# A change to a kernel

A Trainium2 kernel in raw Bass. Each change is traced through the code before it is run; then its result is given, and at the end why.

## The inputs

From the reference program:

~~~python
D_MODEL = 1024
BATCH = 1
SEQ = 512
DEPTH = 2
CHUNK = 64
N_META = 16
N_MIXERS = 2
D_FF = 4 * D_MODEL
EPS = 1e-6
M_HEADS = 8
M_DQK = D_MODEL // (2 * M_HEADS)
M_DV = D_MODEL // M_HEADS
M_QK = M_HEADS * M_DQK
M_V = M_HEADS * M_DV
M_IN = 2 * M_QK + 2 * M_V + 2 * M_HEADS
M_CHUNK = 64
A_HEADS = 8
A_DH = D_MODEL // (2 * A_HEADS)
A_DV = 2 * A_DH
Q_BLOCK = 128
SUBLN_EPS = 1e-5
N_MLSTM = (DEPTH + 1) // 2
N_DIFF = DEPTH // 2
kernel_name = "hybrid_mlstm_diffattn_stream_encoder"
_drawn_inputs = setup_inputs
def setup_inputs(seed: int = 0) -> dict:
    key = jax.random.key(seed)
    ks = jax.random.split(key, 16)
    nrm = jax.random.normal
    f32 = jnp.float32
    x = nrm(ks[0], (BATCH, SEQ, D_MODEL), f32)
    meta_tokens = nrm(ks[1], (N_META, D_MODEL), f32)
    norm_gains = 1.0 + 0.02 * nrm(ks[2], (DEPTH, 2, D_MODEL), f32)
    mlstm_w_in = nrm(ks[3], (N_MLSTM, D_MODEL, M_IN), f32) * D_MODEL ** -0.5
    ig_bias = 0.1 * nrm(ks[4], (N_MLSTM, M_HEADS), f32)
    fg_bias = jnp.linspace(3.0, 6.0, M_HEADS, dtype=f32)[None, :] + 0.1 * nrm(ks[5], (N_MLSTM, M_HEADS), f32)
    mlstm_b_gate = jnp.concatenate([ig_bias, fg_bias], axis=-1)
    mlstm_head_gain = 1.0 + 0.02 * nrm(ks[6], (N_MLSTM, M_V), f32)
    mlstm_w_out = nrm(ks[7], (N_MLSTM, M_V, D_MODEL), f32) * M_V ** -0.5
    diff_w_in = nrm(ks[8], (N_DIFF, D_MODEL, 3 * D_MODEL), f32) * D_MODEL ** -0.5
    diff_lambda = 0.1 * nrm(ks[9], (N_DIFF, 4, A_DH), f32)
    diff_head_gain = 1.0 + 0.02 * nrm(ks[10], (N_DIFF, A_HEADS * A_DV), f32)
    diff_w_out = nrm(ks[11], (N_DIFF, A_HEADS * A_DV, D_MODEL), f32) * (A_HEADS * A_DV) ** -0.5
    mlp_w_up = nrm(ks[12], (DEPTH, D_MODEL, D_FF), f32) * D_MODEL ** -0.5
    mlp_w_down = nrm(ks[13], (DEPTH, D_FF, D_MODEL), f32) * D_FF ** -0.5
    final_gain = 1.0 + 0.02 * nrm(ks[14], (D_MODEL,), f32)
    return {"x": x, "meta_tokens": meta_tokens, "norm_gains": norm_gains,
            "mlstm_w_in": mlstm_w_in, "mlstm_b_gate": mlstm_b_gate,
            "mlstm_head_gain": mlstm_head_gain, "mlstm_w_out": mlstm_w_out,
            "diff_w_in": diff_w_in, "diff_lambda": diff_lambda,
            "diff_head_gain": diff_head_gain, "diff_w_out": diff_w_out,
            "mlp_w_up": mlp_w_up, "mlp_w_down": mlp_w_down, "final_gain": final_gain}
def setup_inputs(seed=0):
    import zlib
    import numpy as np
    out = dict(_drawn_inputs(seed))
    spreads = {}
    factors = {'mlstm_head_gain': 5.08, 'diff_lambda': 8.0, 'diff_head_gain': 7.245, 'final_gain': 2.853}
    for name, (base, spread) in spreads.items():
        noise = np.random.default_rng([zlib.crc32(name.encode()), seed]).standard_normal(out[name].shape)
        drawn = base * np.exp(spread * noise) if base else spread * noise
        out[name] = __import__('jax').numpy.asarray(drawn.astype(out[name].dtype))
    for name, factor in factors.items():
        out[name] = (out[name] * factor).astype(out[name].dtype)
    return out
~~~

## The kernel

This version passes the check below. Parts that the changes do not touch are left out, as marked.

~~~python
from contextlib import ExitStack
import math
import concourse.bass as bass
from concourse import mybir
ALU = mybir.AluOpType
ACT = mybir.ActivationFunctionType
AX = mybir.AxisListType
F32 = mybir.dt.float32
F32R = mybir.dt.float32r
BF16 = mybir.dt.bfloat16
ds = bass.ds
P = 128
D = 1024
NMETA = 16
X = 512
T = NMETA + X
HALF = T // 2
CB = D // P
# ... lines 19 to 63 left out
ALL = [(0, HALF), (HALF, HALF)]
SEQ = [(NMETA, X)]
# ... lines 66 to 84 left out
def wait(eng, sem, value):
    if not isinstance(value, int) or value > 0:
        eng.wait_ge(sem, value)
# ... lines 88 to 98 left out
def program(nc, a, out):
    with ExitStack() as ctx:
        cursor = [(nc.sbuf_base + 63) // 64 * 64]
        limit = nc.sbuf_usable_end
        def place(name, shape, dt, where, end):
            size = 2 if dt == BF16 else 4
            for n in shape[1:]:
                size *= n
            size = (size + 31) // 32 * 32
            assert where[0] + size <= end, (name, where[0] + size - end)
            t = nc.alloc_sbuf_tensor_at(name, shape, dt, offset=where[0])
            where[0] += size
            return t
# ... lines 112 to 115 left out
        yh = new("yh", [P, CB, T], F32R)
        yl = new("yl", [P, CB, T], F32R)
# ... lines 118 to 125 left out
        tbuf = new("tbuf", [P, T])
        abuf_at = cursor[0]
        abuf = new("abuf", [P, T])
# ... lines 129 to 134 left out
        gains = new("gains", [P, 56])
# ... lines 136 to 138 left out
        bias_f = new("bias_f", [64, 1])
        stat = new("stat", [P, 2, 8])
        lam = new("lam", [P, 8])
        ucol = new("ucol", [P, 5, HEADS])
        arena = cursor[0]
        w0 = [arena]
        xin = place("xin", [P, 4, D], F32, w0, limit)
# ... lines 146 to 151 stand in the diff
        dmat = place("dmat", [P, DW], F32, w0, limit)
        phi, plo = (place(n, [P, DW], F32R, w0, limit) for n in ("phi", "plo"))
        dsum_at = w0[0]
        dsum = place("dsum", [P, T], F32, w0, limit)
        dsl = place("dsl", [P, T], F32R, [dsum_at], limit)
        dsh = place("dsh", [P, T], F32R, w0, limit)
        ks, qhs, qls, vh, vl, of, mbc, nmbc = (
# ... lines 159 to 162 left out
        w0 = [arena]
# ... lines 164 to 175 left out
        tb = [tbuf, place("tbuf1", [P, T], F32, w0, limit)]
        ab = [abuf, place("abuf1", [P, T], F32, w0, limit)]
# ... lines 178 to 180 left out
        w0 = [a_at]
# ... lines 182 to 188 left out
        w0 = [arena]
# ... lines 190 to 213 left out
        es = [[place("e00", [P, T], F32, w0, limit), place("e01", [P, T], F32, w0, limit)],
              [tbuf, place("e11", [P, T], F32, w0, limit)]]
        zf = place("zf", [P, X], F32, w0, limit)
        sqh1 = place("sqh1", [P, X], F32R, w0, limit)
        sql1 = place("sql1", [P, X], F32R, [abuf_at + 4 * NMETA], limit)
        hg = place("hg", [P, CB, X], F32, [y_at], y_end)
        fin = place("fin", [P, 4, D], F32, [arena], limit)
        ps = ctx.enter_context(nc.psum_tensor("ps", [P, 8, 512], F32))
        gate_rows = nc.dram_tensor("gate_rows", [2 * HEADS, T], F32).ap()
        def sem(name):
            return ctx.enter_context(nc.semaphore(name))
        def sems(names):
            return [sem(n) for n in names.split()]
        raw_in = [sem(f"raw_in{i}") for i in range(RAW)]
        mrow_in = [sem(f"mrow_in{i}") for i in range(2)]
        nrow_in = [sem(f"nrow_in{i}") for i in range(2)]
# ... lines 230 to 236 stand in the diff
        sqa_done, ah_done, a_ready = sems("sqa_done ah_done a_ready")
        m_raw = [sem(f"m_raw{i}") for i in range(RAW)]
        m_hi, m_lo, s_made, m_done, c_done, m_relu, m_evac = sems("m_hi m_lo s_made m_done c_done m_relu m_evac")
        yn_done, t_made, th_done, tl_done, y2_hi, y2_lo, t1_done = sems("yn_done t_made th_done tl_done y2_hi y2_lo t1_done")
        gate_mm, gate_dve, gate_act, u_t, ucol_rd = sems("gate_mm gate_dve gate_act u_t ucol_rd")
        sq_hi, sq_lo, sq_hi1, sq_lo1 = sems("sq_hi sq_lo sq_hi1 sq_lo1")
        p_done, ph_done, vh_done, vl_done = sems("p_done ph_done vh_done vl_done")
        stack_hi, stack_lo, v_t, dexp, dready, emn_done = sems(
            "stack_hi stack_lo v_t dexp dready emn_done")
        s_done, p_ready, pv_done, den_done, num_rd, den_sq, x_rd, ssq_done, t_rd = sems(
            "s_done p_ready pv_done den_done num_rd den_sq x_rd ssq_done t_rd")
        dsum_first, dsum_done, dsh_done, dsl_done = sems("dsum_first dsum_done dsh_done dsl_done")
        lsig, w_done, hln_done, e_done, rs_rd, z_mul, zh_rd, z_ready = sems(
# ... lines 250 to 253 left out
        qhi_done, qlo_done, khi_done, klo_done, v_t1, vt_rd1, meta_t, meta_rd = sems(
            "qhi_done qlo_done khi_done klo_done v_t1 vt_rd1 meta_t meta_rd")
        pv_done1, pv_rd1, ssq_done1, hln_done1, rs_rd1, z_mul1, zh_rd1 = sems(
# ... lines 257 to 260 left out
        rden_rd, e1_rd, attn_rd, at_t, at_rd, atl_rd = sems("rden_rd e1_rd attn_rd at_t at_rd atl_rd")
        mask_base, mask_half, mask_made, qm_done, vtl_rd1, metal_rd, vm_rd1, vm_dup, meta_dup = sems(
            "mask_base mask_half mask_made qm_done vtl_rd1 metal_rd vm_rd1 vm_dup meta_dup")
        lam_dve, lam_act = sems("lam_dve lam_act")
        hg_done, fsum, fln, frs, fmul_act, fmul_dve = sems("hg_done fsum fln frs fmul_act fmul_dve")
# ... lines 266 to 275 left out
        def tokens(t, spans):
            return halves(t) if len(spans) == 2 else t[:, NMETA:T]
        def mlp_shape(layer):
            return (0, HALF) if layer == 0 else (NMETA, X // 2)
# ... lines 280 to 304 left out
        def _(sp):
# ... lines 306 to 314 left out
            def load(slot, src, split=None):
                if split is not None:
                    sp.wait_ge(split_lo, split)
                sp.dma_start(raw[:, slot, :, :], src).then_inc(raw_in[slot], 16)
            def load_unit(slot, src, split):
                sp.wait_ge(split_lo, split)
# ... lines 321 to 324 left out
            def head0(h, split):
                for j in range(3):
                    if split is not None:
                        sp.wait_ge(split_lo, split + j)
# ... lines 329 to 375 left out
        def _(pool):
# ... lines 377 to 389 left out
            for c in range(1, CB):
                pool.wait_ge(sq_done, c + 1)
                wait(pool, acc_done, c if c > 1 else 0)
                nc.gpsimd.tensor_tensor(acc[:, :], abuf[:, :] if c == 1 else acc[:, :], (abuf, tbuf)[c % 2][:, :],
                                        ALU.add).then_inc(acc_done, 2 if c == 1 else 1)
# ... lines 395 to 401 left out
            def m_row(n, p):
                pool.dma_start(mbc[p][:, :], gate_rows[ds(n, 1), :].broadcast_to([P, T])).then_inc(mrow_in[p], 16)
            def nm_row(n, p):
                pool.dma_start(nmbc[p][:, :], gate_rows[ds(n + HEADS, 1), :].broadcast_to([P, T])).then_inc(nrow_in[p], 16)
# ... lines 406 to 425 left out
            pool.dma_start(lamv[:, :, :], a["diff_lambda"][0:1].broadcast_to([P, 4, DQK])).then_inc(lamv_in, 16)
# ... lines 427 to 434 left out
            nc.gpsimd.affine_select(out=kmask[0:64, :], in_=kmask[0:64, :], compare_op=ALU.is_ge, fill=0.0,
                                    base=-NMETA - 64, pattern=[[1, T]], channel_multiplier=-P).then_inc(mask_base, 1)
# ... lines 437 to 439 left out
            nc.gpsimd.affine_select(out=kmask[0:64, :], in_=kmask[0:64, :], compare_op=ALU.is_ge, fill=0.0,
                                    base=NMETA + P - 1, pattern=[[-1, T]], channel_multiplier=P).then_inc(mask_base, 1)
# ... lines 442 to 451 left out
            with pool.Fori(0, HEADS) as i:
                pool.wait_ge(sq_hi1, i + 1)
                nc.gpsimd.tensor_tensor(sql1[:, :], abuf[:, NMETA:T], sqh1[:, :].bitcast(F32),
                                        ALU.subtract).then_inc(sq_lo1, 1)
        @block.scalar
        def _(act):
            def copy(o, i, scale=1.0):
                return nc.scalar.activation(o, i, ACT.Copy, scale=scale)
            def split(u, k, layer):
                if k % 2 == 0:
                    o = u - (U_OUT0, U_OUT1)[layer]
                    act.wait_ge(raw_in[k // 2], 32 * layer + 16 + 16 * (o == 6) if k == 2 else 16 * layer + 16)
                wait(act, unit_done, u - RING + 1)
                copy(wh[:, k, :, :], raw[:, k // 2, :, P * (k % 2):P * (k % 2) + P]).then_inc(split_hi, 1)
            def split_unit(u, j, layer, head):
                act.wait_ge(unit_in[j], head * 16 + (CAME[layer][j] + 1) * 16)
                if layer == 0 and j == 0:
                    act.wait_ge(half_in, head * 16 + 16)
                wait(act, unit_done, u - 2)
                copy(wh[:, j, :, :], raw[:, j // 2, :, P * (j % 2):P * (j % 2) + P]).then_inc(split_hi, 1)
# ... lines 472 to 480 stand in the diff
                nc.scalar.activation(tokens(rb[:, :], spans), src, ACT.Ln, bias=eps_d[:, 0:1], scale=1.0 / D).then_inc(ln_done, 1)
                act.wait_ge(ln_done, n + 1)
                nc.scalar.activation(tokens(rb[:, :], spans), tokens(rb[:, :], spans), ACT.Exp, scale=-0.5).then_inc(rb_ready, 1)
            nc.scalar.preload_act_table_set("natural_log_exp_and_others")
            act.dma_start(gain_rows[:, :], a["norm_gains"].rearrange("l n (c p) -> (l n c) p", p=P)).then_inc(gains_in, 16)
            act.dma_start(meta_in[:, :], a["meta_tokens"]).then_inc(meta_come, 16)
            for n, (name, first) in enumerate((("mlstm_head_gain", "l"), ("diff_head_gain", "l"), ("final_gain", ""))):
                src = a[name].rearrange("l (c p) -> (l c) p" if first else "(c p) -> c p", p=P)
                act.dma_start(more_rows[8 * n:8 * n + 8, :], src).then_inc(more_in, 16)
            act.wait_ge(meta_t0, 1)
            copy(h[:, :, 0:NMETA], ps[:, 7, 0:P].rearrange("p (c t) -> p c t", t=NMETA)).then_inc(hm_rd, 1)
            act.wait_ge(hm_rd, 1)
# ... lines 493 to 499 stand in the diff
            norm_factor(0, ALL, 4)
            fg = slice(FG_ROW, FG_ROW + HEADS)
            act.wait_ge(gate_dve, 2)
            nc.scalar.activation(gabs[fg, :], gx[fg, :], ACT.Abs).then_inc(gate_act, 1)
            act.wait_ge(gate_act, 1)
            nc.scalar.activation(gexp[fg, :], gabs[fg, :], ACT.Exp, scale=-1.0).then_inc(gate_act, 1)
# ... lines 506 to 518 left out
            def step0(hd, par, pair):
                n1, nxt = hd + 1, exists(hd + 1)
                first = isinstance(hd, int) and hd < 0
                if exists(hd):
                    wait(act, pv_done, hd)
                    for n, (c0, c1) in enumerate(P_CUTS):
                        act.wait_ge(p_done, hd * len(P_CUTS) + (n + 1))
                        rows = 16 if c0 == D_FULL else P
                        copy(phi[0:rows, c0:c1], dmat[0:rows, c0:c1]).then_inc(ph_done, 1)
                if nxt and not first:
                    split_unit(n1 * 3 + 2, 2, 0, n1)
                if exists(hd):
                    act.wait_ge(dsum_done, hd + 1)
                    copy(dsh[:, :], dsum[:, :]).then_inc(dsh_done, 1)
                if exists(hd):
                    act.wait_ge(evac, hd * 3 + 3)
                    wait(act, w_done, hd)
                    nc.scalar.activation(tbuf[:, :], of[par][:, :], ACT.Abs).then_inc(lsig, 1)
                    act.wait_ge(lsig, hd * 3 + 1)
                    nc.scalar.activation(tbuf[:, :], tbuf[:, :], ACT.Exp, scale=-1.0).then_inc(lsig, 1)
                    act.wait_ge(lsig, hd * 3 + 2)
                    nc.scalar.activation(tbuf[:, :], tbuf[:, :], ACT.Ln, bias=1.0).then_inc(lsig, 1)
                if nxt:
                    act.wait_ge(evac, n1 * 3 + 1)
                    wait(act, s_done, hd)
                    copy(ks[1 - par][0:64, :], qkf[64:128, :])
                    copy(qhs[1 - par][0:64, :], qkf[0:64, :])
                    copy(qhs[1 - par][64:128, :], qkf[0:64, :]).then_inc(stack_hi, 1)
                    if first:
                        act.wait_ge(u_t, 1)
                        copy(ucol[:, 0:4, :], ps[:, B_SUM, 0:32].rearrange("p (s g) -> p s g", s=4))
                        copy(ucol[0:16, 4, :], ps[0:16, B_SUM, 32:40])
                        copy(gains[:, 32:56], ps[:, B_SUM, 64:88]).then_inc(ucol_rd, 1)
                elif exists(hd):
                    act.wait_ge(unit_done, U_OUT0)
                    split(U_OUT0 + 2, 2, 0)
                    split(U_OUT0 + 3, 3, 0)
                if exists(hd):
# ... lines 557 to 559 left out
                    for b, t0, t1 in ((B_ND, 0, QSPLIT), (B_ND + 1, QSPLIT, T)):
                        copy(nf[:, t0:t1], ps[:, b, 0:t1 - t0], gains[:, ds(hd + 32, 1)])
                        last = nc.scalar.activation(abuf[:, t0:t1], ps[:, b, 0:t1 - t0], ACT.Square)
                    last.then_inc(num_rd, 1)
                    act.wait_ge(num_rd, hd + 1)
                    copy(sqh[:, :], abuf[:, :]).then_inc(sq_hi, 1)
                if nxt and not first:
                    decays(n1, par, pair)
                if exists(hd):
                    act.wait_ge(den_done, hd + 1)
                    nc.scalar.activation(acc[:, 0:QSPLIT], ps[:, B_ND, 0:QSPLIT], ACT.Square)
                    nc.scalar.activation(acc[:, QSPLIT:T], ps[:, B_ND + 1, 0:T - QSPLIT], ACT.Square).then_inc(den_sq, 1)
# ... lines 572 to 581 left out
                if nxt:
                    act.wait_ge(v_t, n1 + 1)
                    wait(act, pv_done, hd)
                    copy(vh[1 - par][:, 0:4, :], ps[:, B_ND, :].rearrange("p (s e) -> p s e", e=P))
                    copy(vh[1 - par][0:16, 4, :], ps[0:16, B_ND + 1, 0:P]).then_inc(vh_done, 1)
# ... lines 587 to 591 left out
                if exists(hd):
                    act.wait_ge(z_mul, hd + 1)
                    copy(ah[:, ds(hd, 1), :].rearrange("p o t -> p (o t)"), nf[:, :]).then_inc(zh_rd, 1)
            heads_loop(act, 1, step0, tail=0)
            def plain_hi(layer, i, m):
# ... lines 597 to 601 left out
                copy(hi[1 - i % 2][:, slots(i, m), :], raw[:, i % 2, :, P * m:P * m + P]).then_inc(m_hi, 1)
            def out_product(layer, base, n, spans):
                for k in range(8):
                    if k < 4:
                        split(base + k + 4, k, layer)
# ... lines 607 to 609 left out
                    norm_prep(n, k, spans)
            def base_h(n):
                return 8 * (n - 1)
            def mlp(layer, spans):
# ... lines 614 to 616 left out
                def form_hi(i, group):
# ... lines 618 to 620 left out
                    copy(hi[1 - i % 2][:, rows, :], lof[1 - i % 2][:, rows, :]).then_inc(m_hi, 1)
                def natural_hi(i, both):
                    act.wait_ge(m_raw[i % 2], 16 * (PAIRS // 2 * layer + i // 2 + 1))
                    act.wait_ge(m_done, items + last_use(i, "A12" if both else "A22"))
                    if both:
                        copy(hi[1 - i % 2][:, 0:8, :], raw[:, i % 2, :, 0:P]).then_inc(m_hi, 1)
                    else:
                        copy(hi[1 - i % 2][:, 24:28, :], raw[:, i % 2, 4:8, P:2 * P]).then_inc(m_hi, 1)
                def snap(i):
                    act.wait_ge(m_done, items + DONE[i, "A11"])
                    wait(act, c_done, 7 * (ranks + RANK[i] - 1) - 7 + SUMS["U2"])
                    copy(t1[:, 0:w], ps[:, bank_of(i, "A11"), 0:w]).then_inc(t1_done, 1)
# ... lines 633 to 636 left out
                def squares(i, m):
# ... lines 638 to 644 left out
                    nc.scalar.activation(ab[m][:, t0:T], tb[m][:, t0:T], ACT.Square).then_inc(sqa_done, 1)
                    nc.scalar.activation(ah[:, k, t0:T], tb[m][:, t0:T], ACT.Square).then_inc(ah_done, 1)
                def last_down(i, m):
# ... lines 648 to 651 left out
                    else:
                        wait(act, acc_done, 32 + k)
                        nc.scalar.activation(abuf[:, NMETA:T], h[:, k, NMETA:T], ACT.Square).then_inc(sq_done, 1)
                        copy(hg[:, k, :], h[:, k, NMETA:T], gains[:, 48 + k:49 + k]).then_inc(hg_done, 1)
# ... lines 656 to 660 left out
                def scaled_hi(q):
                    act.wait_ge(yn_done, 8 * layer + 8)
                    act.wait_ge(m_done, items + DONE[3, 1])
                    copy(yh[:, 2 * q:2 * q + 2, t0:T], yn[q][:, :, t0:T]).then_inc(y2_hi, 1)
                def forms_hi(n):
                    act.wait_ge(t_made, 8 * layer + 2 * n + 2)
                    f = (0, 2, 1, 3)[n]
                    copy(th[:, f, :, 0:w], tf[:, f, :, 0:w]).then_inc(th_done, 1)
# ... lines 669 to 709 left out
            out_product(0, U_OUT0, 1, ALL)
            act.wait_ge(lam_dve, 2)
            nc.scalar.activation(lam[:, 2:4], lam[:, 0:2], ACT.Exp).then_inc(lam_act, 1)
            mlp(0, ALL)
            act.wait_ge(m_done, N_DONE)
            split_unit(U_IN1 + 2, 2, 1, 0)
            norm_factor(2, ALL)
            def scores(n, i, c):
# ... lines 718 to 720 left out
                w = NMETA + P * (i + 1)
# ... lines 722 to 727 left out
            def turned(hd, n, i):
# ... lines 729 to 731 left out
                copy(ath[:, 0:i + 1, P * i:P * (i + 1)],
                     ps[:, B_TR1, 0:P * (i + 1)].rearrange("p (s t) -> p s t", t=P)).then_inc(at_rd, 1)
            def keys_hi(par, c):
                b0, b1 = 64 * c, 64 - 64 * c
                k = kf1[b0:b0 + 64, :]
                copy(khm[1 - par][c][b0:b0 + 64, :], k)
                copy(klh[1 - par][c][b1:b1 + 64, :], k).then_inc(khi_done, 1)
            def step1(hd, par, pair):
# ... lines 740 to 745 left out
                if exists(hd):
                    act.wait_ge(v_t1, hd + 1)
                    copy(vth1[par][:, :, :], ps[:, B_TR1, :].rearrange("p (s e) -> p s e", e=P)).then_inc(vt_rd1, 1)
                    copy(vmeta[par][0:16, :], ps[0:16, B_TR1 + 1, 0:P]).then_inc(vm_rd1, 1)
                    act.wait_ge(vm_rd1, hd + 1)
                    copy(vmeta[par][32:48, :], vmeta[par][0:16, :].bitcast(F32)).then_inc(vm_dup, 1)
                    if exists(n1):
                        split_unit(n1 * 3 + (U_IN1 + 2), 2, 1, n1)
                    else:
                        act.wait_ge(unit_done, U_OUT1)
                        split(U_OUT1 + 2, 2, 1)
                if exists(hd - 1):
                    act.wait_ge(meta_t, hd)
                    copy(att_meta[0:16, :], ps[0:NMETA, B_TR1, :]).then_inc(meta_rd, 1)
                    act.wait_ge(meta_rd, hd)
                    copy(att_meta[64:80, :], att_meta[0:16, :].bitcast(F32)).then_inc(meta_dup, 1)
# ... lines 762 to 764 left out
                if exists(hd - 1):
                    act.wait_ge(pv_done1, hd)
                    wait(act, z_ready, hd + (HEADS - 1))
                    copy(zf[:, :], ps[:, B_PV1, :], gains[:, ds(hd + 39, 1)])
                    nc.scalar.activation(abuf[:, NMETA:T], ps[:, B_PV1, :], ACT.Square).then_inc(pv_rd1, 1)
                    act.wait_ge(pv_rd1, hd)
                    copy(sqh1[:, :], abuf[:, NMETA:T]).then_inc(sq_hi1, 1)
                if exists(hd):
                    turned(hd, hd * 4, 0)
                if exists(n1):
                    act.wait_ge(evac, n1 * 3 + (U_IN1 + 1))
                    wait(act, sc_done[1], hd * 4)
                    for c in range(2):
                        b0 = 64 * c
                        last = copy(qst[1 - par][c][b0:b0 + 64, :], qf1[b0:b0 + 64, NMETA:T], SCORE_SCALE)
# ... lines 780 to 784 left out
                if exists(n1):
                    for c in range(2):
                        b0 = 64 * c
                        last = copy(qm[1 - par][c][b0:b0 + 64, :], qf1[b0:b0 + 64, NMETA:T], SCORE_SCALE)
                    last.then_inc(qm_done, 1)
                    split_unit(n1 * 3 + (U_IN1 + 3), 0, 1, n1 + 1)
                elif exists(hd):
                    split(U_OUT1 + 3, 3, 1)
# ... lines 793 to 801 left out
                if exists(hd - 1):
                    act.wait_ge(ssq_done1, hd)
                    nc.scalar.activation(acc[:, NMETA:T], ps[:, B_PV1, :], ACT.Ln, bias=eps_s[:, 0:1]).then_inc(hln_done1, 1)
                    act.wait_ge(hln_done1, hd)
                    nc.scalar.activation(acc[:, NMETA:T], acc[:, NMETA:T], ACT.Exp, scale=-0.5).then_inc(rs_rd1, 1)
                if exists(n1):
                    split_unit(n1 * 3 + (U_IN1 + 4), 1, 1, n1 + 1)
                if exists(hd - 1):
                    act.wait_ge(z_mul1, hd)
                    copy(ah[:, ds(hd - 1, 1), NMETA:T].rearrange("p o t -> p (o t)"), zf[:, :]).then_inc(zh_rd1, 1)
# ... lines 812 to 819 left out
            for i in range(4):
                act.wait_ge(out_t[0], i + 1)
                copy(fin[:, i, 0:X], ps[:, OUT_BANKS[i][0], :], lam[:, i:i + 1]).then_inc(fmul_act, 1)
        @block.vector
        def _(dve):
            V = nc.vector
            def split(u, k):
                dve.wait_ge(split_hi, u + 1)
                V.tensor_tensor(wl[:, k, :, :], raw[:, k // 2, :, P * (k % 2):P * (k % 2) + P],
                                wh[:, k, :, :].bitcast(F32), ALU.subtract).then_inc(split_lo, 1)
            def norm_prep(n, b, spans):
                t0 = spans[0][0]
                dve.wait_ge(yh_done, 8 * n + b + 1)
                V.scalar_tensor_tensor(yl[:, b, t0:T], h[:, b, t0:T], gains[:, 8 * n + b:8 * n + b + 1],
                                       yh[:, b, t0:T].bitcast(F32), ALU.mult, ALU.subtract).then_inc(y_ready, 1)
                dve.wait_ge(sq_done, 8 * n + b + 1)
                if b == 0:
                    V.tensor_copy(acc[:, t0:T], abuf[:, t0:T]).then_inc(acc_done, 1)
                else:
                    dve.wait_ge(acc_done, 8 * n + b)
                    V.tensor_tensor(acc[:, t0:T], acc[:, t0:T], abuf[:, t0:T], ALU.add).then_inc(acc_done, 1)
            def scaled(u, k, spans, dest, src=None):
                dve.wait_ge(unit_done, u + 1)
                V.tensor_tensor(tokens(dest, spans), src or banks(k, spans), tokens(rb[:, :], spans), ALU.mult).then_inc(evac, 1)
            dve.wait_ge(gain_t, 1)
            V.tensor_copy(gains[:, 0:32], ps[:, 6, 0:32]).then_inc(gain_rd, 1)
            def x_out(c):
# ... lines 847 to 852 stand in the diff
            V.tensor_copy(gwh[:, :, 0:HEADS], graw[:, :, 0:HEADS])
            V.tensor_copy(gwh[:, :, FG_ROW:FG_ROW + HEADS], graw[:, :, HEADS:2 * HEADS]).then_inc(gwh_done, 1)
            dve.wait_ge(gwh_done, 1)
# ... lines 856 to 869 stand in the diff
            dve.wait_ge(gate_mm, 1)
            V.tensor_tensor(halves(gx[fg, :]), ps[fg, 6:8, 0:HALF], halves(rb[fg, :]), ALU.mult).then_inc(gate_dve, 1)
            dve.wait_ge(gate_dve, 1)
            V.tensor_scalar(gx[fg, :], gx[fg, :], bias_f[fg, 0:1], None, ALU.add).then_inc(gate_dve, 1)
            V.tensor_tensor(halves(gi[:, :]), ps[ig, 6:8, 0:HALF], halves(rb[ig, :]), ALU.mult).then_inc(gate_dve, 1)
            dve.wait_ge(gate_dve, 3)
            V.tensor_scalar(gi[:, :], gi[:, :], bias_i[:, 0:1], None, ALU.add).then_inc(gate_dve, 1)
            dve.wait_ge(gate_act, 3)
            V.scalar_tensor_tensor(glf[ig, :], gx[fg, :], 0.0, gln[fg, :], ALU.min, ALU.subtract).then_inc(gate_dve, 1)
            dve.wait_ge(gate_dve, 5)
            dve.wait_ge(consts, 6)
            V.tensor_tensor_scan(gb[:, :], gone[ig, :], glf[ig, :], 0.0, ALU.mult, ALU.add).then_inc(gate_dve, 1)
            dve.wait_ge(gate_dve, 6)
            V.tensor_tensor(gu[:, :], gi[:, :], gb[:, :], ALU.subtract).then_inc(gate_dve, 1)
# ... lines 884 to 888 left out
            V.tensor_scalar(gnm[:, :], gnm[:, :], -1.0, NM_MAX, ALU.mult, ALU.min).then_inc(gate_dve, 1)
# ... lines 890 to 904 left out
            def step0(hd, par, pair):
                n1, nxt = hd + 1, exists(hd + 1)
                first = isinstance(hd, int) and hd < 0
                if exists(hd):
# ... lines 909 to 911 left out
                    for n, (b, w, c0) in enumerate(P_BANKS):
                        ins = V.scalar_tensor_tensor(dm[:, c0:c0 + w], ps[:, b, 0:w], SCORE_SCALE, dm[:, c0:c0 + w],
                                                     ALU.mult, ALU.mult)
                        if n in (1, 3):
                            ins.then_inc(p_done, 1)
                    V.scalar_tensor_tensor(dm[0:16, D_FULL:DW], ps[0:16, B_S0 + 3, 272:288], SCORE_SCALE,
                                           dm[0:16, D_FULL:DW], ALU.mult, ALU.mult).then_inc(p_done, 1)
                    wait(dve, pv_done, hd)
                    for n, (c0, c1) in enumerate(P_CUTS):
                        rows = 16 if c0 == D_FULL else P
                        dve.wait_ge(ph_done, hd * len(P_CUTS) + (n + 1))
                        last = V.tensor_tensor(plo[0:rows, c0:c1], dm[0:rows, c0:c1],
                                               phi[0:rows, c0:c1].bitcast(F32), ALU.subtract)
                    last.then_inc(p_ready, 1)
                    column_sums(hd)
                    if nxt:
                        scaled(n1 * 3, 0, ALL, qkf[:, :])
                        split(n1 * 3 + 2, 2)
                    dve.wait_ge(dsh_done, hd + 1)
                    V.tensor_tensor(dsl[:, :], dsum[:, :], dsh[:, :].bitcast(F32), ALU.subtract).then_inc(dsl_done, 1)
                    dve.wait_ge(lsig, hd * 3 + 3)
                    V.scalar_tensor_tensor(of[par][:, :], of[par][:, :], 0.0, tbuf[:, :], ALU.min, ALU.subtract).then_inc(w_done, 1)
                if nxt:
                    if first:
                        scaled(0, 0, ALL, qkf[:, :])
                        scaled(1, 1, ALL, vf0[:, :])
                        scaled(2, 0, ALL, of[0][:, :], ps[:, 4:6, 0:HALF])
                    dve.wait_ge(stack_hi, n1 + 1)
                    q, k = qkf[0:64, :], qkf[64:128, :]
                    V.tensor_tensor(ks[1 - par][64:128, :], k, ks[1 - par][0:64, :].bitcast(F32), ALU.subtract)
                    V.tensor_tensor(qls[1 - par][0:64, :], q, qhs[1 - par][0:64, :].bitcast(F32),
                                    ALU.subtract).then_inc(stack_lo, 1)
                if exists(hd):
                    dve.wait_ge(sq_hi, hd + 1)
                    V.tensor_tensor(sql[:, :], abuf[:, :], sqh[:, :].bitcast(F32), ALU.subtract).then_inc(sq_lo, 1)
                if nxt and not first:
                    wait(dve, v_t, n1)
                    scaled(n1 * 3 + 1, 1, ALL, vf0[:, :])
# ... lines 950 to 953 left out
                if nxt:
                    split(n1 * 3 + 3, 0)
                elif exists(hd):
                    split(U_OUT0 + 2, 2)
                    split(U_OUT0 + 3, 3)
                if exists(hd):
                    dve.wait_ge(ssq_done, hd + 1)
                    dve.wait_ge(x_rd, hd + 1)
                    V.scalar_tensor_tensor(acc[:, 0:QSPLIT], acc[:, 0:QSPLIT], EPS, ps[:, B_ND, 0:QSPLIT],
                                           ALU.mult, ALU.add)
                    V.scalar_tensor_tensor(acc[:, QSPLIT:T], acc[:, QSPLIT:T], EPS, ps[:, B_ND + 1, 0:T - QSPLIT],
                                           ALU.mult, ALU.add).then_inc(t_rd, 1)
                if nxt and not first:
                    split(n1 * 3 + 4, 1)
                if exists(hd):
                    dve.wait_ge(hln_done, hd + 1)
                    dve.wait_ge(w_done, hd + 1)
                    V.scalar_tensor_tensor(acc[:, :], acc[:, :], -0.5, of[par][:, :], ALU.mult, ALU.add).then_inc(e_done, 1)
                if nxt and not first:
                    scaled(n1 * 3 + 2, 0, ALL, of[1 - par][:, :])
                if first:
                    dve.wait_ge(ucol_rd, 1)
                    split(4, 1)
                if exists(hd):
                    dve.wait_ge(rs_rd, hd + 1)
                    V.tensor_tensor(nf[:, :], nf[:, :], acc[:, :], ALU.mult).then_inc(z_mul, 1)
                if nxt:
                    dve.wait_ge(vh_done, n1 + 1)
                    V.tensor_tensor(vl[1 - par][:, 0:4, :], ps[:, B_ND, :].rearrange("p (s e) -> p s e", e=P),
                                    vh[1 - par][:, 0:4, :].bitcast(F32), ALU.subtract)
                    V.tensor_tensor(vl[1 - par][0:16, 4, :], ps[0:16, B_ND + 1, 0:P],
                                    vh[1 - par][0:16, 4, :].bitcast(F32), ALU.subtract).then_inc(vl_done, 1)
                if exists(hd):
                    dve.wait_ge(zh_rd, hd + 1)
                    V.tensor_tensor(blk(al, hd), nf[:, :], blk(ah, hd).bitcast(F32), ALU.subtract).then_inc(z_ready, 1)
# ... lines 989 to 996 left out
            def plain_lo(layer, i, m):
                dve.wait_ge(m_hi, layer * N_READY + READY[i, m])
                V.tensor_tensor(lo[1 - i % 2][:, slots(i, m), :], raw[:, i % 2, :, P * m:P * m + P],
                                hi[1 - i % 2][:, slots(i, m), :].bitcast(F32), ALU.subtract).then_inc(m_lo, 1)
            def out_product(layer, base, n, spans):
                for k in range(8):
                    residual(base + k, k, k, spans, ready=n, src=ps[:, 2 * (k % 4):2 * (k % 4) + 2, 0:HALF] if n == 1 else None)
                    if k < 4:
                        split(base + k + 4, k)
                    elif k < 6:
                        plain_lo(layer, 0, k - 4)
                    norm_prep(n, k, spans)
            def mlp(layer, spans):
# ... lines 1010 to 1012 left out
                gain = lambda kb: gains[:, 8 * norm + kb:8 * norm + kb + 1]
                def form(i, name, after):
# ... lines 1015 to 1018 left out
                    x, y, op = {"S1": (a21, a22, ALU.add), "S3": (a11, a21, ALU.subtract),
                                "S2": (f[:, 16:20, :], a11, ALU.subtract), "S4": (a12, f[:, 8:12, :], ALU.subtract)}[name]
# ... lines 1021 to 1027 left out
                def form_lo(i, group):
# ... lines 1029 to 1031 left out
                    V.tensor_tensor(lo[1 - i % 2][:, rows, :], lof[1 - i % 2][:, rows, :],
                                    hi[1 - i % 2][:, rows, :].bitcast(F32), ALU.subtract).then_inc(m_lo, 1)
                def natural_lo(i, both):
                    dve.wait_ge(m_hi, layer * N_READY + READY[i, "A1" if both else "A22"])
                    rows, src = (slice(0, 8), raw[:, i % 2, :, 0:P]) if both else (slice(24, 28), raw[:, i % 2, 4:8, P:2 * P])
                    V.tensor_tensor(lo[1 - i % 2][:, rows, :], src, hi[1 - i % 2][:, rows, :].bitcast(F32),
                                    ALU.subtract).then_inc(m_lo, 1)
# ... lines 1039 to 1073 left out
                def act_lo(i, m):
                    b, k = block_of(i, m), 2 * (i % 8) + m
                    dve.wait_ge(ah_done, b + 1)
                    V.tensor_tensor(al[:, k, t0:T], ab[m][:, t0:T], ah[:, k, t0:T].bitcast(F32), ALU.subtract).then_inc(a_ready, 1)
                def evacuate(i, m):
                    dve.wait_ge(m_done, items + DONE[i, m])
                    src = plain_out(layer, i, m)
                    if is_up(i):
# ... lines 1082 to 1084 left out
                        V.scalar_tensor_tensor(tokens(tb[m][:, :], spans), src, 0.0, tokens(rb[:, :], spans),
                                               ALU.max, ALU.mult).then_inc(m_evac, 1)
# ... lines 1087 to 1089 left out
                    if i >= PAIRS - 4:
# ... lines 1091 to 1094 left out
                        else:
                            dve.wait_ge(sq_done, 32 + k + 1)
                            if k == 0:
                                V.tensor_copy(acc[:, NMETA:T], abuf[:, NMETA:T]).then_inc(acc_done, 1)
                            else:
                                dve.wait_ge(acc_done, 32 + k)
                                V.tensor_tensor(acc[:, NMETA:T], acc[:, NMETA:T], abuf[:, NMETA:T], ALU.add).then_inc(acc_done, 1)
                def scaled_y(b0):
# ... lines 1103 to 1105 left out
                    for b in range(b0, b0 + 4):
                        V.scalar_tensor_tensor(yn[b // 2][:, b % 2, t0:T], h[:, b, t0:T], gain(b), rb[:, t0:T],
                                               ALU.mult, ALU.mult).then_inc(yn_done, 1)
                def y_forms(n):
# ... lines 1110 to 1114 left out
                    for q in range(2):
                        top, low, o = yn[q], yn[2 + q], slice(2 * q, 2 * q + 2)
                        x, y = ((top[:, :, mid:T], top[:, :, t0:mid]), (low[:, :, mid:T], top[:, :, mid:T]),
                                (low[:, :, mid:T], tf[:, 0, o, 0:w]), (low[:, :, t0:mid], tf[:, 1, o, 0:w]))[n]
                        V.tensor_tensor(tf[:, f, o, 0:w], x, y, ALU.subtract).then_inc(t_made, 1)
                def scaled_lo(q):
                    dve.wait_ge(y2_hi, 4 * layer + q + 1)
                    V.tensor_tensor(yl[:, 2 * q:2 * q + 2, t0:T], yn[q][:, :, t0:T],
                                    yh[:, 2 * q:2 * q + 2, t0:T].bitcast(F32), ALU.subtract).then_inc(y2_lo, 1)
                def forms_lo(n):
# ... lines 1125 to 1127 left out
                    V.tensor_tensor(tl[:, f, :, 0:w], tf[:, f, :, 0:w], th[:, f, :, 0:w].bitcast(F32), ALU.subtract).then_inc(tl_done, 1)
# ... lines 1129 to 1193 left out
            V.tensor_tensor(lamv[:, 2, :], lamv[:, 2, :], lamv[:, 3, :], ALU.mult).then_inc(lam_dve, 1)
# ... lines 1195 to 1197 left out
            V.scalar_tensor_tensor(lam[:, 4:5], lam[:, 3:4], -LAMBDA_INIT, lam[:, 2:3], ALU.add, ALU.subtract).then_inc(lam_dve, 1)
            V.tensor_scalar(gains[:, 40:48], gains[:, 40:48], 1.0 - LAMBDA_INIT, None, ALU.mult).then_inc(lam_dve, 1)
# ... lines 1200 to 1216 left out
            def weights(hd, n, i):
# ... lines 1218 to 1223 left out
                V.tensor_scalar(e[1][:, 0:w], e[1][:, 0:w], stat[:, i % 2, 5:6], lam[:, 4:5], ALU.mult, ALU.mult).then_inc(e1_rd, 1)
# ... lines 1225 to 1228 left out
                V.scalar_tensor_tensor(attn[:, i, 0:w], e[0][:, 0:w], stat[:, i % 2, 4:5], e[1][:, 0:w],
                                       ALU.mult, ALU.add).then_inc(attn_rd, 1)
            def keys_lo(n1, par, c):
                dve.wait_ge(khi_done, n1 * 2 + (c + 1))
                b0 = 64 * c
                V.tensor_tensor(klh[1 - par][c][b0:b0 + 64, :], kf1[b0:b0 + 64, :],
                                khm[1 - par][c][b0:b0 + 64, :].bitcast(F32), ALU.subtract).then_inc(klo_done, 1)
            def turned_lo(n, i):
                dve.wait_ge(at_rd, n + 1)
                V.tensor_tensor(atl[:, 0:i + 1, P * i:P * (i + 1)],
                                ps[:, B_TR1, 0:P * (i + 1)].rearrange("p (s t) -> p s t", t=P),
                                ath[:, 0:i + 1, P * i:P * (i + 1)].bitcast(F32), ALU.subtract).then_inc(atl_rd, 1)
            def values_lo(hd, par):
# ... lines 1242 to 1245 left out
                V.tensor_tensor(vmeta[par][64:80, :], ps[0:16, B_TR1 + 1, 0:P],
                                vmeta[par][0:16, :].bitcast(F32), ALU.subtract).then_inc(vtl_rd1, 1)
            def meta_lo(hd):
                dve.wait_ge(meta_rd, hd + 1)
                V.tensor_tensor(att_meta[32:48, :], ps[0:NMETA, B_TR1, :],
                                att_meta[0:16, :].bitcast(F32), ALU.subtract).then_inc(metal_rd, 1)
            def step1(hd, par, pair):
# ... lines 1253 to 1285 left out
                if exists(n1):
                    keys_lo(n1, par, 0)
                    split(n1 * 3 + (U_IN1 + 3), 0)
                elif exists(hd):
                    split(U_OUT1 + 3, 3)
# ... lines 1291 to 1296 left out
                if exists(hd - 1):
                    dve.wait_ge(rs_rd1, hd)
                    V.tensor_tensor(zf[:, :], zf[:, :], acc[:, NMETA:T], ALU.mult).then_inc(z_mul1, 1)
                if exists(n1):
                    wait(dve, v_t1, n1)
                    scaled(n1 * 3 + (U_IN1 + 2), 0, ALL, vf1[:, :],
# ... lines 1303 to 1306 left out
                if exists(n1):
                    split(n1 * 3 + (U_IN1 + 4), 1)
                if exists(hd - 1):
                    dve.wait_ge(zh_rd1, hd)
                    V.tensor_tensor(blk(al, hd - 1)[:, NMETA:T], zf[:, :], blk(ah, hd - 1)[:, NMETA:T].bitcast(F32),
                                    ALU.subtract).then_inc(z_ready, 1)
# ... lines 1313 to 1316 left out
            for i in range(4):
                dve.wait_ge(out_t[1], i + 1)
                V.tensor_scalar(fin[:, i, X:D], ps[:, OUT_BANKS[i][1], :], lam[:, i:i + 1], None, ALU.mult).then_inc(fmul_dve, 1)
        @block.tensor
        def _(pe):
            mm = nc.tensor.matmul
            def blocks(u, slot, mh, ml, spans, bank, free, kb0=0, kb1=CB, block_wait=None):
# ... lines 1324 to 1326 left out
                for kb in range(kb0, kb1):
                    if block_wait is not None:
                        block_wait(kb)
                    for n, (w, m) in enumerate(((wh, mh), (wh, ml), (wl, mh))):
                        for s, (t0, w_) in enumerate(spans):
                            last = mm(ps[:, bank + s, 0:w_], w[:, slot, kb, :], m[:, kb, t0:t0 + w_],
                                      start=(kb == 0 and n == 0), stop=(kb == CB - 1 and n == 2))
# ... lines 1334 to 1340 left out
            def mean_squares(n, spans, bank=B_SUM):
                pe.wait_ge(acc_done, 8 * n + 8)
# ... lines 1343 to 1345 left out
            def y_block(n):
                return lambda kb: pe.wait_ge(y_ready, 8 * n + kb + 1)
            def z_block(layer):
                return lambda kb: pe.wait_ge(z_ready, HEADS * layer + kb + 1)
            def part0(n1, j, kb0, kb1):
# ... lines 1351 to 1354 left out
                blocks(n1 * 3 + j, j, yh, yl, ALL, bank, 0 if first else n1 * 3 + min(j, 1), kb0, kb1)
            def out_part0(k, kb0, kb1):
                if kb0 == 0 and k > 0:
                    pe.wait_ge(p_ready, HEADS)
                blocks(U_OUT0 + k, k, ah, al, ALL, 2 * k, U_OUT0, kb0, kb1, z_block(0))
# ... lines 1360 to 1370 left out
            def step0(hd, par, pair):
# ... lines 1372 to 1409 left out
                if exists(hd):
                    pe.wait_ge(den_sq, hd + 1)
                    pe.wait_ge(sq_lo, hd + 1)
                    for b, t0, t1 in ((B_ND, 0, QSPLIT), (B_ND + 1, QSPLIT, T)):
                        for m, sq in enumerate((sqh, sql)):
                            last = mm(ps[:, b, 0:t1 - t0], head_mean[:, :], sq[:, t0:t1], start=(m == 0), stop=(m == 1))
# ... lines 1416 to 1426 left out
                    pe.wait_ge(ucol_rd, 1)
                if nxt:
                    pe.wait_ge(evac, n1 * 3 + 2)
                    wait(pe, t_rd, n1)
                    for s, (t0, w) in enumerate(TILES0):
                        o = ps[:, B_ND, P * s:P * (s + 1)] if w == P else ps[0:w, B_ND + 1, 0:P]
                        last = nc.tensor.transpose(o, vf0[:, t0:t0 + w], ident[:, :])
# ... lines 1434 to 1440 stand in the diff
            pe.wait_ge(ident_made, 1)
            pe.wait_ge(gains_in, 16)
            nc.tensor.transpose(ps[:, 6, 0:32], gain_rows[:, :], ident[0:32, 0:32]).then_inc(gain_t, 1)
            pe.wait_ge(meta_come, 16)
            for c in range(CB):
                last = nc.tensor.transpose(ps[:, 7, NMETA * c:NMETA * (c + 1)], meta_in[:, P * c:P * (c + 1)],
                                           ident[0:NMETA, 0:NMETA])
            last.then_inc(meta_t0, 1)
            turn_x(0)
            turn_x(1)
            pe.wait_ge(gw_ready, 1)
# ... lines 1452 to 1460 stand in the diff
                                  start=(kb == 0 and n == 0), stop=(kb == CB - 1 and n == 2))
                if kb == CB - 1:
                    last.then_inc(gate_mm, 1)
                    mean_squares(0, ALL, 4)
                if kb >= 1:
                    part0(0, 0, kb - 1, kb)
                if kb >= 4:
                    part0(0, 1, kb - 4, kb - 3)
# ... lines 1469 to 1476 left out
            for k in range(3, 8):
                blocks(U_OUT0 + k, k % 4, ah, al, ALL, 2 * (k % 4), U_OUT0 + k - 3)
# ... lines 1479 to 1485 left out
            def mlp(layer, spans):
# ... lines 1487 to 1491 left out
                def plain(i, m):
# ... lines 1493 to 1505 left out
                    mh, ml = (yh, yl) if is_up(i) else (ah, al)
                    for kb in range(CB):
                        if (i, m) == (0, 0):
                            pe.wait_ge(y_ready, 8 * norm + kb + 1)
                        if not is_up(i) and i % 8 == 4 and m == 0:
                            pe.wait_ge(a_ready, 8 * (4 * layer + i // 8) + kb + 1)
                        for n, (x, y) in enumerate(((hi, mh), (hi, ml), (lo, mh))):
                            for s, (c0, cw) in enumerate(spans):
                                last = mm(ps[:, b + s, 0:cw], x[half][:, 20 * m + kb, :], y[:, kb, c0:c0 + cw],
                                          start=(kb == 0 and n == 0), stop=(kb == CB - 1 and n == 2))
                    last.then_inc(m_done, 1)
                def product(i, name):
# ... lines 1518 to 1538 left out
                    for kb in range(4):
                        if name in FORM:
                            mh, ml = th[:, FORM[name], kb, 0:w], tl[:, FORM[name], kb, 0:w]
                        else:
                            k, n0 = (kb if name == "A11" else 4 + kb), (mid if name == "S4" else t0)
                            mh, ml = yh[:, k, n0:n0 + w], yl[:, k, n0:n0 + w]
                        for n, (x, y) in enumerate(((hi, mh), (hi, ml), (lo, mh))):
                            last = mm(ps[:, bank, 0:w], x[1 - i % 2][:, row + kb, :], y,
                                      start=(kb == 0 and n == 0), stop=(kb == 3 and n == 2))
# ... lines 1548 to 1558 left out
            mlp(0, ALL)
            def part(n1, j, kb0, kb1, block_wait=None):
# ... lines 1561 to 1567 left out
                blocks(n1 * 3 + (U_IN1 + j), j, yh, yl, SEQ if j == 0 else ALL, bank, free, kb0, kb1, block_wait)
            def scores(n, i, par):
                w = NMETA + P * (i + 1)
                cuts = [(0, w)] if i < 3 else ALL
# ... lines 1572 to 1579 left out
            def turn(n, i):
                pe.wait_ge(attn_rd, n + 1)
                wait(pe, atl_rd, n)
                for s in range(i + 1):
                    last = nc.tensor.transpose(ps[:, B_TR1, P * s:P * (s + 1)],
                                               attn[:, i, NMETA + P * s:NMETA + P * (s + 1)], ident[:, :])
# ... lines 1586 to 1596 left out
            def turn_meta(n):
                pe.wait_ge(vtl_rd1, min(n + 2, HEADS) if isinstance(n, int) else n + 2)
                pe.wait_ge(atl_rd, n * 4 + 4)
                for i in range(4):
                    last = nc.tensor.transpose(ps[0:NMETA, B_TR1, P * i:P * (i + 1)], attn[:, i, 0:NMETA], ident[:, :])
                last.then_inc(meta_t, 1)
            def squares(n):
                pe.wait_ge(pv_rd1, n + 1)
                pe.wait_ge(sq_lo1, n + 1)
                for m, sq in enumerate((sqh1, sql1)):
                    last = mm(ps[:, B_PV1, :], head_mean[:, :], sq[:, :], start=(m == 0), stop=(m == 1))
# ... lines 1608 to 1707 left out
            pe.wait_ge(acc_done, 40)
# ... lines 1709 to 1734 left out
~~~

## The check

Each version is built for the chip and then run in the instruction-level simulator with its race detector on. The run must end, and the outputs must be finite and agree with the reference within bounds. A version can fail by a data race, a semaphore race, a deadlock, NaN or inf, wrong values, a read of memory that it has not written, or a refusal by the build. The simulator fills memory that was never written with NaN and refuses most reads of bytes that still belong to an earlier tile.

## Change 1, to the kernel above

~~~diff
--- before.py
+++ after.py
@@ -146,6 +146,7 @@
         meta_in = place("meta_in", [NMETA, D], F32, w0, limit)
         gain_rows = place("gain_rows", [32, P], F32, w0, limit)
         more_rows = place("more_rows", [24, P], F32, w0, limit)
+        ym = place("ym", [P, CB, NMETA], F32, w0, limit)
         w0 = [arena]
         qkf, vf0, nf = (place(n, [P, T], F32, w0, limit) for n in ("qkf", "vf0", "nf"))
         sqh, sql = (place(n, [P, T], F32R, w0, limit) for n in ("sqh", "sql"))
@@ -230,7 +231,7 @@
         small_in, gains_in, more_in, meta_come, lamv_in, m_sent, nm_sent, out_sent = sems("small_in gains_in more_in meta_come lamv_in m_sent nm_sent out_sent")
         ones_made, consts, ident_made, gain_t, gain_rd, gw_zero, gwh_done, gw_ready = sems(
             "ones_made consts ident_made gain_t gain_rd gw_zero gwh_done gw_ready")
-        x_t, hx_rd, meta_t0, hm_rd = sems("x_t hx_rd meta_t0 hm_rd")
+        x_t, hx_rd, meta_t0, hm_rd, ym_made, ym_hi, ym_lo = sems("x_t hx_rd meta_t0 hm_rd ym_made ym_hi ym_lo")
         split_hi, split_lo, unit_done, evac = sems("split_hi split_lo unit_done evac")
         h_ready, yh_done, y_ready, sq_done, acc_done, sum_done, ln_done, rb_ready = sems(
             "h_ready yh_done y_ready sq_done acc_done sum_done ln_done rb_ready")
@@ -472,9 +473,8 @@
             def norm_prep(n, b, spans):
                 t0 = spans[0][0]
                 copy(yh[:, b, t0:T], h[:, b, t0:T], gains[:, 8 * n + b:8 * n + b + 1]).then_inc(yh_done, 1)
-                wait(act, acc_done, 8 * n + b if n > 0 else b - 1)
-                sq = tbuf if n == 0 and b % 2 else abuf
-                nc.scalar.activation(sq[:, t0:T], h[:, b, t0:T], ACT.Square).then_inc(sq_done, 1)
+                act.wait_ge(acc_done, 8 * n + b)
+                nc.scalar.activation(abuf[:, t0:T], h[:, b, t0:T], ACT.Square).then_inc(sq_done, 1)
             def norm_factor(n, spans, bank=B_SUM):
                 act.wait_ge(sum_done, n + 1)
                 src = ps[:, bank:bank + 2, 0:HALF] if len(spans) == 2 else ps[:, bank, 0:X]
@@ -493,7 +493,12 @@
             act.wait_ge(gain_rd, 1)
             for c in range(CB):
                 act.wait_ge(hx_rd, c + 1)
-                norm_prep(0, c, ALL)
+                copy(yh[:, c, NMETA:T], h[:, c, NMETA:T], gains[:, c:c + 1]).then_inc(yh_done, 1)
+                if c == 0:
+                    act.wait_ge(ym_made, 1)
+                    copy(yh[:, :, 0:NMETA], ym[:, :, :]).then_inc(ym_hi, 1)
+                wait(act, acc_done, c - 1)
+                nc.scalar.activation((tbuf if c % 2 else abuf)[:, :], h[:, c, :], ACT.Square).then_inc(sq_done, 1)
                 if c in (0, 2):
                     split_unit(c // 2, c // 2, 0, 0)
             split_unit(2, 2, 0, 0)
@@ -847,6 +852,10 @@
                 dve.wait_ge(x_t, c + 1)
                 V.tensor_copy(h[:, c, NMETA:T], ps[:, 4 + c % 2, :]).then_inc(hx_rd, 1)
             x_out(0)
+            dve.wait_ge(hm_rd, 1)
+            V.tensor_tensor(ym[:, :, :], h[:, :, 0:NMETA],
+                            gains[:, 0:CB].rearrange("p (c o) -> p c o", o=1).broadcast_to([P, CB, NMETA]),
+                            ALU.mult).then_inc(ym_made, 1)
             x_out(1)
             dve.wait_ge(small_in, 3 * 16)
             dve.wait_ge(gw_zero, 2)
@@ -856,14 +865,20 @@
             V.tensor_tensor(gwl[:, :, 0:HEADS], graw[:, :, 0:HEADS], gwh[:, :, 0:HEADS].bitcast(F32), ALU.subtract)
             V.tensor_tensor(gwl[:, :, FG_ROW:FG_ROW + HEADS], graw[:, :, HEADS:2 * HEADS],
                             gwh[:, :, FG_ROW:FG_ROW + HEADS].bitcast(F32), ALU.subtract).then_inc(gw_ready, 1)
-            for c in range(CB):
+            dve.wait_ge(ym_hi, 1)
+            V.tensor_tensor(yl[:, :, 0:NMETA], ym[:, :, :], yh[:, :, 0:NMETA].bitcast(F32), ALU.subtract).then_inc(ym_lo, 1)
+            def low(c):
                 dve.wait_ge(yh_done, c + 1)
-                V.scalar_tensor_tensor(yl[:, c, :], h[:, c, :], gains[:, c:c + 1], yh[:, c, :].bitcast(F32),
+                V.scalar_tensor_tensor(yl[:, c, NMETA:T], ps[:, 4 + c % 2, :], gains[:, c:c + 1], yh[:, c, NMETA:T].bitcast(F32),
                                        ALU.mult, ALU.subtract).then_inc(y_ready, 1)
-                if c in (1, 3):
-                    split(c // 2, c // 2)
+            for c in range(0, CB, 2):
+                low(c)
+                low(c + 1)
+                if c in (0, 4):
+                    split(c // 4, c // 4)
                 if c + 2 < CB:
                     x_out(c + 2)
+                    x_out(c + 3)
             ig, fg = slice(0, HEADS), slice(FG_ROW, FG_ROW + HEADS)
             split(2, 2)
             dve.wait_ge(rb_ready, 1)
@@ -1434,7 +1449,7 @@
                     last.then_inc(v_t, 1)
             def turn_x(c):
                 pe.wait_ge(x_in[c // 2], 16)
-                wait(pe, hx_rd, c - 1)
+                wait(pe, y_ready, c - 1)
                 for i in range(4):
                     last = nc.tensor.transpose(ps[:, 4 + c % 2, P * i:P * (i + 1)], xin[:, i, P * c:P * (c + 1)], ident[:, :])
                 last.then_inc(x_t, 1)
@@ -1452,9 +1467,11 @@
             pe.wait_ge(gain_rd, 1)
             pe.wait_ge(hm_rd, 1)
             for kb in range(CB):
+                pe.wait_ge(y_ready, kb + 1)
                 if kb + 2 < CB:
                     turn_x(kb + 2)
-                pe.wait_ge(y_ready, kb + 1)
+                if kb == 0:
+                    pe.wait_ge(ym_lo, 1)
                 for n, (w, m) in enumerate(((gwh, yh), (gwh, yl), (gwl, yh))):
                     for s, (t0, w_) in enumerate(ALL):
                         last = mm(ps[0:40, 6 + s, 0:w_], w[:, kb, :], m[:, kb, t0:t0 + w_],
~~~

### Trace

1. Hunks in order.
 - `ym` [128, 8, 16] F32 (512 bytes per partition) is placed after `more_rows` in the first arena overlay.
 - Semaphores `ym_made`, `ym_hi`, `ym_lo` are added.
 - ACT `norm_prep` loses its n == 0 forms.
 - ACT's first loop scales only columns NMETA:T into `yh`; at c = 0 it also copies `ym` into `yh[:, :, 0:NMETA]`.
 - DVE forms `ym` from `h` and `gains` between `x_out(0)` and `x_out(1)`.
 - DVE forms the meta part of `yl`, then `low(c)` reads PSUM banks 4 and 5 instead of `h`. The loop runs in pairs, and the splits move to c = 0 and 4.
 - PE `turn_x` waits on `y_ready` instead of `hx_rd`.
 - PE's gate loop waits on `y_ready` before `turn_x(kb + 2)`, and on `ym_lo` at kb = 0.

2. Placement. The printed places give `xin` 16384 bytes, `meta_in` 4096, `gain_rows` 512 and `more_rows` 512. So `ym` covers arena bytes 21504 to 22016. The later overlay has five [P, T] tiles (10560 bytes), then `dmat`, `phi` and `plo`. The columns 528 + 400 + 272 + 144 + 16 suggest DW = 1360, which puts `ym` under `plo` from byte 21440. Is `plo` written before `ym` is dead? ACT's read ends with `ym_hi`. DVE's read ends with `ym_lo`, which PE takes before any gate matmul at kb = 0. `plo` is written only after `ph_done` in head 0, far downstream of those matmuls. That closes it for `plo`; placements in lines 159 to 213 are partly unseen.

3. PSUM reuse in `turn_x`. For c = 2, `wait(pe, y_ready, 1)` requires `low(0)` to have finished reading bank 4. Could `x_out(0)` still be reading that bank? `low(0)` waits `yh_done` 1, and ACT gives that after `hx_rd` 1, so `x_out(0)` has ended too. For c = 7 the wait is `y_ready` 6, that is `low(5)` on bank 5. For c = 0 and 1 the values are -1 and 0, so `wait` skips them. PE writes one bank while DVE reads only a bank already handed over by `x_t`, so there is no collision.

4. Deadlock, first trips.
 - PE does `turn_x(0)`, `turn_x(1)`, then waits `gw_ready`. DVE does `x_out(0)`, `ym`, `x_out(1)`, then the gate weights up to `gw_ready`.
 - ACT at c = 0 has `hx_rd` 1, increments `yh_done`, then takes `ym_made` and gives `ym_hi`. DVE then gives `ym_lo` and goes to `low(0)` and `low(1)`.
 - PE at kb = 0 gets `y_ready` 1 and does `turn_x(2)`; at kb = 1 it gets `y_ready` 2 and does `turn_x(3)` before `part0(0, 0, 0, 1)`.
 - DVE's `split(0, 0)` needs `split_hi` 1, which ACT gives at c = 0. `x_out(2)` and `x_out(3)` then follow.

5. Middle and last trips. At c = 2 DVE runs `low(2)` and `low(3)`, and PE at kb = 2 and 3 issues `turn_x(4)` and `turn_x(5)` for the two `x_out` calls. At c = 4, `low(4)`, `low(5)` and `split(1, 1)` all precede `x_out(6)`. PE at kb = 4 issues `turn_x(6)` and then `part0(0, 1, 0, 1)`, which presumably needs the second split. That split depends on `low(5)`, hence on `turn_x(5)` at kb = 3, already issued. At kb = 5 `turn_x(7)` needs `y_ready` 6, which `low(5)` gave. The last pair is `low(6)` and `low(7)`. No cycle appears.

6. Squares. ACT at c = 2 needs `acc_done` 1 and at c = 3 needs 2. Pool's add at c = 1 increments by 2 after reading both `abuf` and `tbuf`. This is the old n == 0 formula, and n > 0 keeps 8n + b. The Square reads all of `h[:, c, :]`: its meta columns follow `act.wait_ge(hm_rd, 1)`, the rest `hx_rd`.

7. Values. `ps[:, 4 + c % 2, :]` has 512 columns, matching NMETA:T, and equals what `x_out(c)` copied into `h`. The meta halves use the same gain columns 0 to 7. `low` has one PSUM tensor input, one SBUF tensor input and one pointer scalar, and writes SBUF; the one-PSUM-input limit holds. The broadcast operand of `ym` is a step-0 inner dimension in SBUF, and partitions stay in dim 0.

8. The inputs of the new `ym` instruction. It reads `h[:, :, 0:NMETA]`, written by ACT and covered by `dve.wait_ge(hm_rd, 1)`. It also reads `gains[:, 0:CB]`. Who writes that, and what orders it? The writer is DVE's own `V.tensor_copy(gains[:, 0:32], ps[:, 6, 0:32]).then_inc(gain_rd, 1)`. Between them DVE waits only `x_t` 1 and `hm_rd` 1; it has no wait on `gain_rd`.

9. Does either wait carry `gain_rd` indirectly? `x_t` 1 comes from PE's `turn_x(0)`, whose predecessors on PE wait `ident_made`, `gains_in`, `meta_come` and `x_in`. PE's `wait_ge(gain_rd, 1)` stands after `turn_x(1)`. `hm_rd` comes from ACT's copy after `meta_t0`; ACT's `wait_ge(gain_rd, 1)` stands after that copy and after its own `hm_rd` wait. Neither path contains `gain_rd`.

10. Is DVE queue order enough? The Trainium skill's VectorE page says the drain between Vector instructions does not make a same-engine read-after-write safe, and that a semaphore is normally needed. It also reports that one intervening DVE op removed the stale read on silicon, and `x_out(0)`'s copy does intervene, so data may well come out right. A measurement of stale bytes is not an ordering edge, however. The kernel itself puts `dve.wait_ge(w_done, hd + 1)` before re-reading `of[par]`, which DVE wrote several DVE instructions earlier.

11. The old readers of `gains` on DVE were ordered. The former loop waited `yh_done`, which ACT gives after its `gain_rd` wait; `low` still does. Only the moved-forward `ym` read lacks the edge. `ym` itself is reread on DVE after `ym_hi`, which closes that one.

12. Ranking. Space, deadlock, PSUM reuse and values hold on the printed lines. The remaining fault is the unordered DVE write and read of `gains[:, 0:8]`, present on every schedule and met near the start. The forecast is a data race report on `gains`. The doubt is whether the detector accepts two Vector instructions separated by one copy.

Verdict before the run: it fails with a data race (chance of passing: 14 in 100).

### Result

The version failed with a data race.

~~~text
RaceCondition: Single-core race (core 0)
READ(gains_64) without proper synchronization with prior op WRITE(gains_64) which is DVE instruction #1, but this READ is only synchronized with DVE instructions through #0.
Prior Instruction I-2595 : DVE TensorCopy wait:S[gain_t]>=1 out=[dt.float32@gains_64_set:[[56, 128], [1, 32]]] in=[dt.float32@ps_set+3072:[[4096, 128], [1, 32]]]  update:S[gain_rd]++1
Current Instruction I-2599 : DVE TensorTensor wait:S[hm_rd]>=1 out=[dt.float32@ym_76_set:[[128, 128], [1, 128]]] in=[dt.float32@h_49_set:[[4224, 128], [528, 8], [1, 16]], dt.float32@gains_64_set:[[56, 128], [1, 8], [0, 16]]] op=AluOpType.mult  update:S[ym_made]++1
~~~

## Trying a fix

Steps 8 to 10 found this fault. The message's READ is I-2599, the `ym` TensorTensor on `gains_64`; the WRITE is I-2595, DVE instruction #1, which gives `gain_rd`. The read is synchronized only through #0. A DVE wait on `gain_rd` must precede it.

~~~diff
--- before.py
+++ after.py
@@ -854,4 +854,5 @@
             x_out(0)
             dve.wait_ge(hm_rd, 1)
+            dve.wait_ge(gain_rd, 1)
             V.tensor_tensor(ym[:, :, :], h[:, :, 0:NMETA],
                             gains[:, 0:CB].rearrange("p (c o) -> p c o", o=1).broadcast_to([P, CB, NMETA]),
~~~

`gain_rd` is incremented only by the copy that writes `gains[:, 0:32]`, earlier in the same queue, so waiting for 1 orders the read and cannot deadlock. No count or placement changes. Later `low` reads keep their path through `yh_done`. The remaining risk is a second fault the first one hid: an overlay of `ym` in left-out lines, or a count in the reordered startup. The traced steps on those points look sound. Chance of passing: 82 in 100.

The patched version passed the check.

The run confirms that the added wait clears the race and brings no deadlock in the simulator; the patched version was not run on a chip. It cures the fault and gives up no part of the change, because the copy it waits for already precedes the read in DVE's queue. Moving ACT's `act.wait_ge(gain_rd, 1)` before the copy that gives `hm_rd` would also mend it. That no left-out line also increments `gain_rd` is a guess.

## Why change 1 failed

The checker's message shows the deciding rule: DVE queue order does not count as ordering, so a read needs a wait that carries the earlier write's completion, or an explicit drain between the two. Before the change, DVE's wait on `yh_done` carried it through ACT.

Harm on a chip is unclear: the VectorE page of the Trainium skill also measured that one intervening DVE op removes the stale read, and `x_out(0)`'s copy is one. No run on a chip is shown.

The trace in hindsight. The forecast was right. Steps 8 and 9 decided it, and they hold. The result settles step 12's doubt: the checker does not accept one intervening copy as ordering. The patched version's pass agrees with the closings in steps 2 to 7 as far as the simulator goes. Step 2 inferred DW = 1360 from unprinted cuts and left lines 159 to 213 open; step 5 guessed at `part0`'s waits with "presumably".

To carry over. When an added instruction reads a tile earlier than any former reader did, check that its engine has waited on the writer's semaphore, or on another one whose increment is ordered after that write, even when the writer is an earlier instruction on the same Vector queue (there an explicit drain between the two serves too).
